# A change to a kernel

A Trainium2 kernel in raw Bass. Each change is traced through the code before it is run; then its result is given, and at the end why.

## The inputs

From the reference program:

~~~python
D_MODEL = 2048
BATCH = 1
SEQ = 512
DEPTH = 1
HEAD_DIM = 128
N_MIX_HEADS = D_MODEL // HEAD_DIM
FOX_HEADS = N_MIX_HEADS // 2
NSA_HEADS = N_MIX_HEADS - FOX_HEADS
NSA_KV_HEADS = 2
NSA_GROUP = NSA_HEADS // NSA_KV_HEADS
N_BRANCH = 3
D_FF = 4 * D_MODEL
ROPE_THETA = 10000.0
Q_BLOCK = 128
CMP_LEN = 32
CMP_STRIDE = 16
CMP_HIDDEN = 2 * HEAD_DIM
SEL_BLOCK = 64
SEL_TOPK = 16
WINDOW = 512
NORM_EPS = 1e-6
ATTN_SCALE = HEAD_DIM ** -0.5
FOX_W = FOX_HEADS * HEAD_DIM
NSA_W = NSA_HEADS * HEAD_DIM
KV_W = NSA_KV_HEADS * HEAD_DIM
IN_SIZES = (FOX_W, FOX_W, FOX_W, FOX_HEADS, NSA_W, KV_W, KV_W, KV_W, KV_W, KV_W, KV_W, N_BRANCH * NSA_HEADS)
D_IN = 3 * FOX_W + FOX_HEADS + NSA_W + 6 * KV_W + N_BRANCH * NSA_HEADS
kernel_name = 'hybrid_fox_nsa_block'
_drawn_inputs = setup_inputs
def setup_inputs(seed: int = 0) -> dict:
    key = jax.random.key(seed)
    ks = jax.random.split(key, 24)
    L = DEPTH
    f32 = jnp.float32
    def nrm(k, shape, scale):
        return jax.random.normal(k, shape, f32) * scale
    return {
        'x': nrm(ks[0], (BATCH, SEQ, D_MODEL), 1.0),
        'c': nrm(ks[1], (BATCH, D_MODEL), 1.0),
        'w_ada': nrm(ks[2], (L, D_MODEL, 6 * D_MODEL), D_MODEL ** -0.5),
        'b_ada': nrm(ks[3], (L, 6 * D_MODEL), 0.02),
        'norm1_g': 1.0 + nrm(ks[4], (L, D_MODEL), 0.05),
        'w_in': nrm(ks[5], (L, D_MODEL, D_IN), D_MODEL ** -0.5),
        'b_forget': jax.random.uniform(ks[6], (L, FOX_HEADS), f32, 1.0, 4.0),
        'fox_q_norm': 1.0 + nrm(ks[7], (L, HEAD_DIM), 0.05),
        'fox_k_norm': 1.0 + nrm(ks[8], (L, HEAD_DIM), 0.05),
        'nsa_q_norm': 1.0 + nrm(ks[9], (L, HEAD_DIM), 0.05),
        'cmp_k_norm': 1.0 + nrm(ks[10], (L, HEAD_DIM), 0.05),
        'slc_k_norm': 1.0 + nrm(ks[11], (L, HEAD_DIM), 0.05),
        'win_k_norm': 1.0 + nrm(ks[12], (L, HEAD_DIM), 0.05),
        'cmp_pe_k': nrm(ks[13], (L, CMP_LEN, HEAD_DIM), 0.2),
        'cmp_w1_k': nrm(ks[14], (L, CMP_LEN * HEAD_DIM, CMP_HIDDEN), (CMP_LEN * HEAD_DIM) ** -0.5),
        'cmp_w2_k': nrm(ks[15], (L, CMP_HIDDEN, HEAD_DIM), CMP_HIDDEN ** -0.5),
        'cmp_pe_v': nrm(ks[16], (L, CMP_LEN, HEAD_DIM), 0.2),
        'cmp_w1_v': nrm(ks[17], (L, CMP_LEN * HEAD_DIM, CMP_HIDDEN), (CMP_LEN * HEAD_DIM) ** -0.5),
        'cmp_w2_v': nrm(ks[18], (L, CMP_HIDDEN, HEAD_DIM), CMP_HIDDEN ** -0.5),
        'w_out': nrm(ks[19], (L, D_MODEL, D_MODEL), D_MODEL ** -0.5),
        'norm2_g': 1.0 + nrm(ks[20], (L, D_MODEL), 0.05),
        'w_up': nrm(ks[21], (L, D_MODEL, D_FF), D_MODEL ** -0.5),
        'w_down': nrm(ks[22], (L, D_FF, D_MODEL), D_FF ** -0.5),
    }
def setup_inputs(seed=0):
    import zlib
    import numpy as np
    out = dict(_drawn_inputs(seed))
    spreads = {}
    factors = {'norm1_g': 4.072,
     'fox_q_norm': 8.0,
     'fox_k_norm': 8.0,
     'nsa_q_norm': 8.0,
     'cmp_k_norm': 8.0,
     'slc_k_norm': 8.0,
     'win_k_norm': 8.0,
     'cmp_pe_k': 8.0,
     'cmp_pe_v': 4.72,
     'norm2_g': 2.743}
    for name, (base, spread) in spreads.items():
        noise = np.random.default_rng([zlib.crc32(name.encode()), seed]).standard_normal(out[name].shape)
        drawn = base * np.exp(spread * noise) if base else spread * noise
        out[name] = jnp.asarray(drawn.astype(out[name].dtype))
    for name, factor in factors.items():
        out[name] = (out[name] * factor).astype(out[name].dtype)
    return out
~~~

## The kernel

This version passes the check below. Parts that the changes do not touch are left out, as marked.

~~~python
from collections import namedtuple
from contextlib import ExitStack
import numpy as np
import concourse.bass as bass
from concourse import mybir
F32 = mybir.dt.float32
F32R = mybir.dt.float32r
ALU = mybir.AluOpType
ACT = mybir.ActivationFunctionType
AX = mybir.AxisListType
ds = bass.ds
class Names:
    pass
P = 128
T = 512
TM = T // P
D = 2048
KT = D // P
HD = 128
FOX = 8
NSA = 8
NG = 2
FF = 4 * D
CMP_LEN, CMP_STRIDE = 32, 16
NCMP = (T - CMP_LEN) // CMP_STRIDE + 1
CW = 32
CMP_HID = 2 * HD
NB_IN = 11
FOX_COLS = 3 * FOX * HD
# ... lines 30 to 35 stand in the diff
NEG = -1e30
C_ID, C_CAUSAL, C_FLAG, C_NFLAG, C_M1, C_M2, C_N1, C_N2, C_END = 0, 128, 256, 300, 344, 352, 360, 361, 362
N_MASK, N_NEG, N_COS, N_SIN, N_END = 0, 512, 1024, 1536, 2048
PAIR_CMP = 2 * NB_IN
PAIR_OUT = PAIR_CMP + 4
PAIR_FF = PAIR_OUT + 8
CHUNKS = 8
PAIR_END = PAIR_FF + 8 * CHUNKS
ROUND_OUT = NB_IN
ROUND_FF = ROUND_OUT + 4
def host_constants():
    p = np.arange(P)[:, None]
    base = np.zeros((P, C_END), np.float32)
    base[:, C_ID:C_ID + P] = np.eye(P)
    base[:, C_CAUSAL:C_CAUSAL + P] = np.where(np.arange(P)[None, :] <= p, 0.0, NEG)
    flag = np.zeros((NB_IN, 4), np.float32)
    flag[[0, 1, 2, 3, 6, 7]] = 1.0
    flag[9:11, 0:2] = 1.0
# ... lines 54 to 63 stand in the diff
    t = m * P + p[:, :, None]
    for g in range(NG):
        see = (n // CW == g) & (n % CW < NCMP) & ((n % CW) * CMP_STRIDE + CMP_LEN - 1 <= t)
        nsa[:, N_MASK + g * 256:N_MASK + (g + 1) * 256] = see.reshape(P, 256)
        nsa[:, N_NEG + g * 256:N_NEG + (g + 1) * 256] = np.where(see, 0.0, NEG).reshape(P, 256)
    half = HD // 2
    inv = np.float32(10000.0) ** (-np.arange(half, dtype=np.float32) / np.float32(half))
    ang = (np.arange(T, dtype=np.float32)[:, None] * inv[None, :]).astype(np.float32)
    cos, sin = np.cos(ang), np.sin(ang)
    cos2 = np.concatenate([cos, cos], 1).reshape(TM, P, HD).transpose(1, 0, 2)
    sin2 = np.concatenate([-sin, sin], 1).reshape(TM, P, HD).transpose(1, 0, 2)
    nsa[:, N_COS:N_COS + 512] = cos2.reshape(P, 512)
    nsa[:, N_SIN:N_SIN + 512] = sin2.reshape(P, 512)
    return base, nsa
def load_unit(sp, s, pair, slot, src, first=False):
    if not first:
        sp.wait_ge(s.w_lo_ready, 2 * pair + slot - 1)
    sp.dma_start(s.w_raw[:, slot], src).then_inc(s.w_landed[slot], 16)
def split_hi(nc, act, s, pair, slot, first=False):
    act.wait_ge(s.w_landed[slot], 16 * (pair + 1))
    if not first:
        act.wait_ge(s.unit_used, 2 * pair + slot - 1)
    nc.scalar.activation(s.w_hi[:, slot], s.w_raw[:, slot], ACT.Copy).then_inc(s.w_hi_ready, 1)
def split_lo(nc, dve, s, pair, slot):
    dve.wait_ge(s.w_hi_ready, 2 * pair + slot + 1)
    nc.vector.tensor_tensor(s.w_lo[:, slot], s.w_raw[:, slot], s.w_hi[:, slot].bitcast(F32),
                            ALU.subtract).then_inc(s.w_lo_ready, 1)
# ... lines 91 to 147 left out
def modulate_vector(nc, dve, s, g, q):
    for e in range(0, 4, 2):
        dve.wait_ge(q.turned, 4 * g + e + 2)
        nc.vector.tensor_scalar(q.tmp[:, e + 1, :], q.banks[(e + 1) % len(q.banks)][:, :], q.a[:, ds(4 * g + e + 1, 1)],
                                q.b[:, ds(4 * g + e + 1, 1)], ALU.mult, ALU.add).then_inc(q.b_done, 1)
        for o in (e, e + 1):
            dve.wait_ge(q.hi, 4 * g + o + 1)
            nc.vector.tensor_tensor(tile(s.act_lo, 4 * g + o), q.tmp[:, o, :], tile(s.act_hi, 4 * g + o).bitcast(F32),
                                    ALU.subtract).then_inc(q.lo, 1)
# ... lines 157 to 175 left out
def phase_start(nc, A, s):
    with ExitStack() as ctx:
        sb = lambda name, shape, dt=F32: ctx.enter_context(nc.sbuf_tensor(name, shape, dt))
        sem = s.sem
# ... lines 180 to 183 left out
        tmp = sb("mod1_tmp", [P, 4, T])
# ... lines 185 to 200 left out
        def _(sp):
            sp.dma_start(s.base[:, :], A.base).then_inc(consts_in, 16)
# ... lines 203 to 235 left out
        def _(pool):
            nc.gpsimd.memset(rows[:, 1, :], 0.0).then_inc(rows_zero, 1)
            nc.gpsimd.memset(s.ones[:, :], 1.0).then_inc(ones_set, 1)
            nc.gpsimd.memset(s.wz[:, KT * NZ:KT * NZ + P], 0.0).then_inc(ones_set, 1)
# ... lines 240 to 280 left out
        def _(dve):
            dve.wait_ge(c_exp, 1)
            nc.vector.tensor_scalar(s.c_col[:, 1, :], s.c_col[:, 0, :], 1.0, None, ALU.add).then_inc(c_ready, 1)
# ... lines 284 to 286 left out
            nc.vector.tensor_tensor(s.c_col[:, 3, :], s.c_col[:, 2, :], s.cols2[:, 0:KT], ALU.mult).then_inc(c_ready, 1)
            nc.vector.tensor_copy(s.ident_bf[:, :], s.ident).then_inc(scaled, 1)
            nc.vector.tensor_copy(s.causal_bf[:, :], s.base[:, C_CAUSAL:C_CAUSAL + P]).then_inc(scaled, 1)
            nc.vector.tensor_scalar(s.fq_gain[:, :], s.cols2[:, 16:17], SCALE, None, ALU.mult).then_inc(scaled, 1)
            dve.wait_ge(c_ready, 3)
            def steps(g, ks):
                for k in ks:
                    dve.wait_ge(ada_in[k % SLOTS], 32 * (2 * g + k // SLOTS + 1))
                    for r in range(2):
                        part, c = acc[:, g % 2], s.c_col[:, 3, 2 * k + r:2 * k + r + 1]
                        if k + r == 0:
                            nc.vector.tensor_scalar(part, ada_raw[:, 0, 0], c, None, ALU.mult).then_inc(ada_used, 1)
                        else:
                            dve.wait_ge(ada_used, 2 * (STEPS * g + k) + r)
                            nc.vector.scalar_tensor_tensor(out=part, in0=ada_raw[:, k % SLOTS, r], scalar=c, in1=part,
                                                           op0=ALU.mult, op1=ALU.add).then_inc(ada_used, 1)
            steps(0, range(3))
            dve.wait_ge(sq_done, TM)
            nc.vector.tensor_scalar(ssq[:, 4:8], ssq[:, 0:4], 1.0 / D, EPS, ALU.mult, ALU.add).then_inc(ms_ready, 1)
# ... lines 306 to 308 left out
            for m in range(TM):
                nc.vector.tensor_scalar(xn[:, m, :], xn[:, m, :], ssq[:, 12 + m:13 + m], None,
                                        ALU.mult).then_inc(xn_ready, 1)
            dve.wait_ge(gains_in, 48)
            nc.vector.tensor_scalar(s.gain_bc[:, 0, :], s.gain_bc[:, 0, :], SCALE, None, ALU.mult).then_inc(scaled, 1)
            steps(0, range(3, STEPS))
            split_lo(nc, dve, s, 0, 0)
            for g in range(4):
# ... lines 317 to 320 left out
                nc.vector.tensor_tensor(s.mod[:, 1, c], s.mb[2][:, 0:4], s.cols1[:, c], ALU.add).then_inc(mod_part, 1)
                nc.vector.tensor_tensor(s.mod[:, 4, c], s.mb[2][:, 4:8], s.cols1[:, KT + 4 * g:KT + 4 * g + 4],
                                        ALU.add).then_inc(mod_part, 1)
                dve.wait_ge(mod_part, 2 * g + 2)
                nc.vector.scalar_tensor_tensor(out=s.mod[:, 0, c], in0=s.mod[:, 4, c], scalar=1.0,
                                               in1=s.cols1[:, 96 + 4 * g:100 + 4 * g], op0=ALU.add,
                                               op1=ALU.mult).then_inc(q.mod_ready, 1)
# ... lines 328 to 337 left out
def phase_project(nc, A, s):
    with ExitStack() as ctx:
        sb = lambda name, shape, dt=F32: ctx.enter_context(nc.sbuf_tensor(name, shape, dt))
        sem = s.sem
# ... lines 342 to 361 left out
        def _(sp):
            for g, sct in enumerate((2, 5)):
                sp.dma_start(s.gate_bc[g][:, :], A.b_ada[0, sct * D:(sct + 1) * D].partition_broadcast(P)).then_inc(bias_in, 16)
            wz = s.wz[:, 0:KT * NZ].rearrange("p (k n) -> p k n", n=NZ)
# ... lines 366 to 380 left out
            def column(i):
                return i * 512 + (i // 6) * FOX
            loads(1, True, first=True)
            sp.dma_start(wz[:, :, 0:FOX], src[:, :, FZ:FZ + FOX]).then_inc(s.wz_in, 16)
            sp.dma_start(wz[:, :, FOX:32], src[:, :, GZ:GZ + 24]).then_inc(s.wz_in, 16)
            sp.dma_start(wz[:, :, 32:NZ], src[:, :, FZ:FZ + FOX]).then_inc(s.wz_in, 16)
# ... lines 387 to 420 left out
        def _(pe):
# ... lines 422 to 438 left out
            for k in range(KT):
                c = slice(k * NZ, k * NZ + P)
# ... lines 441 to 444 left out
        def _(dve):
            def step(j, slot, uses, first):
# ... lines 447 to 450 left out
                nc.vector.scalar_tensor_tensor(out=sct, in0=ada_raw[:, slot, :], scalar=s.c_col[:, 3, ds(j % KT, 1)],
                                               in1=sct, op0=ALU.mult, op1=ALU.add).then_inc(ada_used, 1)
# ... lines 453 to 457 left out
            def statistics(i):
                for m in range(TM):
                    dve.wait_ge(squared, 4 * i + m + 1)
                    nc.vector.tensor_reduce(st[:, 0, 4 * m:4 * m + 4],
                                            sq[m % 2][:, :].rearrange("p (h d) -> p h d", h=4),
                                            AX.X, ALU.add).then_inc(summed, 1)
                dve.wait_ge(summed, 4 * i + 4)
                nc.vector.tensor_scalar(st[:, 1, :], st[:, 0, :], 1.0 / HD, EPS, ALU.mult, ALU.add).then_inc(ms, 1)
# ... lines 466 to 469 left out
                flag = s.base[:, ds(C_FLAG + 4 * i, 4)].unsqueeze(1).broadcast_to([P, TM, 4])
                nflag = s.base[:, ds(C_NFLAG + 4 * i, 4)].unsqueeze(1).broadcast_to([P, TM, 4])
                nc.vector.tensor_tensor(r, r, flag, ALU.mult).then_inc(rstd, 1)
                dve.wait_ge(rstd, 3 * i + 2)
                nc.vector.tensor_tensor(r, r, nflag, ALU.add).then_inc(rstd, 1)
                dve.wait_ge(rstd, 3 * i + 3)
                for m in range(TM):
                    v = stage[:, m, :].rearrange("p (h d) -> p h d", h=4)
                    nc.vector.tensor_tensor(v, v, st[:, 3, 4 * m:4 * m + 4].unsqueeze(2).broadcast_to([P, 4, HD]),
                                            ALU.mult).then_inc(normed, 1)
# ... lines 480 to 484 left out
            nc.vector.tensor_tensor(wz_lo[:, :], s.wz[:, 0:ZW], wz_hi[:, :].bitcast(F32), ALU.subtract).then_inc(wzl, 1)
# ... lines 486 to 490 left out
            for e, sct in enumerate(SUMS_ORDER):
                for n in range(4):
                    dve.wait_ge(sum_ready, 4 * e + n + 1)
                    part = slice(n * 512, (n + 1) * 512)
                    if e < 2:
                        nc.vector.tensor_tensor(s.gate_bc[e][:, part], s.mb[n % 2][:, :], s.gate_bc[e][:, part],
                                                ALU.add).then_inc(sum_read, 1)
                    else:
                        nc.vector.tensor_tensor(ada_raw[:, e % 2, part].rearrange("p (k c) -> p k c", k=4),
                                                s.mb[n % 2][:, :].rearrange("p (k c) -> p k c", k=4),
                                                s.ident.unsqueeze(1).broadcast_to([P, 4, P]), ALU.mult).then_inc(sum_read, 1)
            work(SUMS_BLOCK, False, units=(3, 4))
            dve.wait_ge(sum_read, 16)
            for e in range(2):
                nc.vector.tensor_reduce(s.mod[:, 4 + e, :], ada_raw[:, e, :].rearrange("p (k c) -> p k c", k=KT), AX.X,
                                        ALU.add).then_inc(col_done, 1)
            statistics(SUMS_BLOCK)
            work(SUMS_BLOCK + 1, False)
            dve.wait_ge(col_done, 2)
            nc.vector.tensor_tensor(s.mod[:, 3, :], s.mod[:, 4, :], s.cols1[:, 3 * KT:4 * KT], ALU.add).then_inc(col_done, 1)
            nc.vector.tensor_tensor(s.mod[:, 5, :], s.mod[:, 5, :], s.cols1[:, 4 * KT:5 * KT], ALU.add).then_inc(col_done, 1)
            dve.wait_ge(col_done, 4)
            nc.vector.scalar_tensor_tensor(out=s.mod[:, 2, :], in0=s.mod[:, 5, :], scalar=1.0,
                                           in1=s.cols1[:, 112:128], op0=ALU.add, op1=ALU.mult).then_inc(col_done, 1)
            statistics(SUMS_BLOCK + 1)
        @block.gpsimd
        def _(pool):
            nc.gpsimd.memset(acc[:, :, :], 0.0).then_inc(acc_zero, 1)
            with pool.Fori(0, NB_IN) as i:
                for m in range(TM):
                    pool.wait_ge(normed, 4 * i + m + 1)
                    pool.dma_start(s.proj[ds(i, 1), m].rearrange("o p n -> (o p) n"), stage[:, m, :]).then_inc(stored[m], 16)
            for m in range(TM):
                pool.wait_ge(stored[m], 16 * NB_IN)
def phase_compress(nc, A, s):
    with ExitStack() as ctx:
        sb = lambda name, shape, dt=F32: ctx.enter_context(nc.sbuf_tensor(name, shape, dt))
# ... lines 528 to 533 stand in the diff
        xb = sb("xb", [P, XW])
# ... lines 535 to 541 stand in the diff
        zeroed = sem("wz_zero")
        z_sums, kc_in = s.z_sums, s.kcv_in
        zs, za, gtr, g_ready = sem("z_vector"), sem("z_scalar"), sem("gates_turned"), s.gates_ready
        ktr, ktr_read, x_ready, xh, xl = sem("kcv_turned"), sem("kcv_read"), sem("xb_ready"), sem("xb_hi_ready"), sem("xb_lo_ready")
        h_exp, h_vec, h_tr, h_trr = sem("hid_exp"), sem("hid_vec"), sem("hid_turned"), sem("hid_turned_read")
        k2, k2s, k2v, k2t, k2r = sem("cmp_out"), sem("cmp_out_sq"), sem("cmp_out_vec"), sem("cmp_out_turned"), s.cmp_ready
        hfree = sem("hid_free")
        block = ctx.enter_context(nc.Block())
        @block.sync
        def _(sp):
            sp.wait_ge(zeroed, 3)
            sp.dma_start(zb[0:FOX, :], A.b_forget.rearrange("l h -> h l")).then_inc(zb_in, 16)
            sp.dma_start(zb[32:NZ, :], A.b_forget.rearrange("l h -> h l")).then_inc(zb_in, 16)
            for kv, w in enumerate((A.cmp_w2_k, A.cmp_w2_v)):
                sp.dma_start(w2[:, kv], w.rearrange("l (k p) n -> p (l k) n", p=P)).then_inc(w2_in, 16)
            load_unit(sp, s, PAIR_CMP + 1, 1, w_cmp_unit(A.cmp_w1_k, 3))
# ... lines 558 to 563 stand in the diff
            nc.gpsimd.memset(xb[:, :], 0.0).then_inc(zeroed, 1)
            nc.gpsimd.memset(kst[:, :], 0.0).then_inc(zeroed, 1)
        @block.tensor
        def _(pe):
            pe.wait_ge(kc_in, 64)
            for e in range(4):
                if e >= 2:
                    pe.wait_ge(ktr_read, e - 1)
                for m in range(TM):
                    mm = nc.tensor.transpose(s.mb[1 + e % 2][:, m * P:(m + 1) * P], kcv[:, m, e * HD:(e + 1) * HD], s.ident)
                mm.then_inc(ktr, 1)
            pe.wait_ge(ktr_read, 4)
            def hidden_unit(kv, u):
                pair, slot = PAIR_CMP + 2 * kv + u // 2, u % 2
                pe.wait_ge(s.w_lo_ready, 2 * pair + slot + 1)
                wh = s.w_hi[:, slot].rearrange("p a (b n) -> p (a b) n", b=2)
                wl = s.w_lo[:, slot].rearrange("p a (b n) -> p (a b) n", b=2)
                for e in range(8):
                    l = 8 * u + e
                    c = slice(l * 64, l * 64 + P)
                    mm = three_products(nc, s.mb[2 + kv][:, 0:256], xb_hi[:, c], xb_lo[:, c],
                                        wh[:, e, :], wl[:, e, :], l == 0, l == CMP_LEN - 1)
# ... lines 586 to 591 left out
            def second_layer(kv):
                pe.wait_ge(h_trr, kv + 1)
                pe.wait_ge(w2_in, 32)
                for c in range(2):
                    mm = nc.tensor.matmul(s.gb[kv][0:64, 0:HD], hidT[:, c, :], w2[:, kv, c, :], start=c == 0, stop=c == 1)
# ... lines 597 to 609 left out
            pe.wait_ge(zs, 5)
            for m in range(TM):
                mm = nc.tensor.transpose(s.mb[0][:, m * NZ:(m + 1) * NZ], z[:, 3, m * P:(m + 1) * P], s.ident[0:NZ, 0:NZ])
# ... lines 613 to 616 left out
        def _(act):
# ... lines 618 to 623 left out
            act.wait_ge(zs, 1)
# ... lines 625 to 635 left out
            def read_hidden(kv):
                act.wait_ge(h_tr, kv + 1)
                nc.scalar.activation(hidT[:, :, :], s.mb[1][:, 0:P].rearrange("p (c n) -> p c n", c=2), ACT.Copy).then_inc(h_trr, 1)
# ... lines 639 to 642 left out
            act.wait_ge(zs, 2)
# ... lines 644 to 662 left out
        def _(dve):
            def windows(kv):
                xv = xb[:, 0:CMP_LEN * 64].rearrange("p (l g n) -> p l g n", g=NG, n=CW)
                for g in range(NG):
                    src = kcvT[:, 2 * kv + g, :].rearrange("p (n b) -> p b n", b=CMP_STRIDE)
                    for a in range(2):
                        pe_l = s.cols2[:, 22 + 32 * kv + 16 * a:22 + 32 * kv + 16 * a + 16]
                        nc.vector.tensor_tensor(xv[:, 16 * a:16 * a + 16, g, 0:NCMP], src[:, :, a:a + NCMP],
                                                pe_l.unsqueeze(2).broadcast_to([P, 16, NCMP]), ALU.add).then_inc(x_ready, 1)
# ... lines 672 to 675 left out
            nc.vector.tensor_tensor(xb_lo[:, :], xb[:, :], xb_hi[:, :].bitcast(F32), ALU.subtract).then_inc(xl, 1)
# ... lines 677 to 682 left out
            nc.vector.tensor_scalar(z[:, 0, :], s.mb[0][0:NZ, :], zb[:, :], None, ALU.add).then_inc(zs, 1)
# ... lines 684 to 686 left out
            nc.vector.tensor_scalar(z[:, 2, :], z[:, 2, :], 1.0, None, ALU.add).then_inc(zs, 1)
            nc.vector.tensor_scalar(z[:, 3, :], z[:, 3, :], 1.0, None, ALU.add).then_inc(zs, 1)
            dve.wait_ge(zs, 3)
            nc.vector.tensor_scalar(z[:, 4, :], z[:, 0, :], 0.0, None, ALU.min).then_inc(zs, 1)
            split_lo(nc, dve, s, PAIR_CMP + 2, 0)
            dve.wait_ge(xh, 2)
            nc.vector.tensor_tensor(xb_lo[:, :], xb[:, :], xb_hi[:, :].bitcast(F32), ALU.subtract).then_inc(xl, 1)
            def silu(kv):
                dve.wait_ge(h_exp, 2 * kv + 2)
                nc.vector.tensor_scalar(hid[:, 2, :], hid[:, 1, :], 1.0, None, ALU.add).then_inc(h_vec, 1)
                dve.wait_ge(h_vec, 3 * kv + 1)
                nc.vector.reciprocal(hid[:, 4, :], hid[:, 2, :]).then_inc(h_vec, 1)
                dve.wait_ge(h_vec, 3 * kv + 2)
                nc.vector.tensor_tensor(hid[:, 3, :], hid[:, 0, :], hid[:, 4, :], ALU.mult).then_inc(h_vec, 1)
            split_lo(nc, dve, s, PAIR_CMP + 2, 1)
            silu(0)
            nc.vector.reciprocal(z[:, 3, :], z[:, 3, :]).then_inc(zs, 1)
            split_lo(nc, dve, s, PAIR_CMP + 3, 0)
            dve.wait_ge(za, 4)
            dve.wait_ge(zs, 5)
            nc.vector.tensor_tensor(z[:, 4, :], z[:, 4, :], z[:, 1, :], ALU.subtract).then_inc(zs, 1)
            nc.vector.memset(z[:, 2, :], 1.0).then_inc(zs, 1)
            split_lo(nc, dve, s, PAIR_CMP + 3, 1)
# ... lines 710 to 723 stand in the diff
            nc.vector.tensor_copy(s.gates[:, :, :], s.mb[0][:, 0:TM * NZ].rearrange("p (m n) -> p m n", m=TM)).then_inc(g_ready, 1)
ORDER = (0, 1, 3, 2)
def item_scores(nc, pe, s, a, I, at, qT, kT, aux, early):
    n = ORDER[at]
    w = (n + 1) * P
    if not early:
        pe.wait_ge(a.p_ready, I - 1)
    bank = s.gb[at % 2]
    nc.tensor.matmul(bank[:, n * P:w], s.ident_bf[:, :], s.causal_bf[:, :], start=True, stop=False, skip_group_check=True)
    if aux is not None:
        nc.tensor.matmul(bank[:, 0:w], aux[:, n * P:(n + 1) * P], s.auxR[:, 0:w], start=False, stop=False,
                         skip_group_check=True)
    nc.tensor.matmul(bank[:, 0:w], qT[:, n * P:(n + 1) * P], kT(w), start=False, stop=True,
                     skip_group_check=True).then_inc(a.s_done, 1)
def item_max(nc, dve, s, a, I, at):
    dve.wait_ge(a.s_done, I + 1)
    nc.vector.tensor_reduce(a.nmax[:, at:at + 1], s.gb[at % 2][:, 0:(ORDER[at] + 1) * P], AX.X, ALU.max,
                            negate=True).then_inc(a.max_ready, 1)
def item_exp(nc, act, s, a, I, at, early):
    w = (ORDER[at] + 1) * P
    act.wait_ge(a.max_ready, I + 1)
# ... lines 745 to 753 left out
def item_normalise(nc, dve, s, a, I, at, gate):
    dve.wait_ge(a.r_ready, 2 * I + 2)
    part = a.p[:, at, 0:(ORDER[at] + 1) * P]
    if gate is None:
        nc.vector.tensor_scalar(part, part, a.rinv[:, 1, at:at + 1], None, ALU.mult).then_inc(a.pn_ready, 1)
    else:
        nc.vector.tensor_scalar(part, part, a.rinv[:, 1, at:at + 1], gate(ORDER[at]), ALU.mult, ALU.mult).then_inc(a.pn_ready, 1)
# ... lines 761 to 780 left out
def attention_state(nc, s, sb, sem, tag):
    a = Names()
    a.p = s.w_raw[:, 1]
    a.pT = sb(tag + "pT", [P, 2, T])
# ... lines 785 to 790 left out
def sparse_state(ctx, nc, s):
    sb = lambda name, shape, dt=F32: ctx.enter_context(nc.sbuf_tensor(name, shape, dt))
    sem = s.sem
    q = Names()
    q.tabs = sb("nsa_tabs", [P, N_END])
    q.cos = q.tabs[:, N_COS:N_COS + 512].rearrange("p (m d) -> p m d", m=TM)
    q.sin = q.tabs[:, N_SIN:N_SIN + 512].rearrange("p (m d) -> p m d", m=TM)
    q.raw, q.gained_x, q.roped_x = (sb("nsa_" + name, [P, 2, TM, HD]) for name in ("raw", "gained_x", "roped_x"))
    q.ra, q.rb = sb("rope_a", [P, TM, HD]), sb("rope_b", [P, TM, HD])
    q.kT = sb("nsa_kT", [P, 2 * NG, T])
    q.tabs_in, q.q_in, q.k_in = sem("nsa_tabs_in"), [sem(f"nsa_q_in{i}") for i in range(2)], sem("nsa_k_in")
    q.gained, q.roped, q.r_a, q.r_b = sem("nsa_gained"), sem("nsa_roped"), sem("rope_a_done"), sem("rope_b_done")
    return q
def rope(nc, pool, q, t, e):
    x = q.gained_x
    pool.wait_ge(q.gained, t + 1)
    nc.gpsimd.tensor_tensor(q.ra[:, :, :], x[:, e], q.cos, ALU.mult).then_inc(q.r_a, 1)
    nc.gpsimd.tensor_tensor(q.rb[:, :, 0:64], x[:, e, :, 64:HD], q.sin[:, :, 0:64], ALU.mult).then_inc(q.r_b, 1)
    nc.gpsimd.tensor_tensor(q.rb[:, :, 64:HD], x[:, e, :, 0:64], q.sin[:, :, 64:HD], ALU.mult).then_inc(q.r_b, 1)
    pool.wait_ge(q.r_a, t + 1)
    pool.wait_ge(q.r_b, 2 * t + 2)
    nc.gpsimd.tensor_tensor(q.roped_x[:, e], q.ra[:, :, :], q.rb[:, :, :], ALU.add).then_inc(q.roped, 1)
NK = 2 * NG
def phase_fox(nc, A, s):
    with ExitStack() as ctx:
        sb = lambda name, shape, dt=F32: ctx.enter_context(nc.sbuf_tensor(name, shape, dt))
# ... lines 817 to 826 stand in the diff
        @block.sync
        def _(sp):
            def load(j, e, first=False):
                for x in range(3):
                    if not first and x == 0:
                        sp.wait_ge(turned, 2 * (2 * j + e) - 2)
                    if not first and x == 2:
                        sp.wait_ge(a.pv_done, 4 * (2 * j + e) - 4)
                    src = s.proj[ds(2 * x + j // 2, 1), :, :, ds((j % 2) * 256 + e * HD, HD)]
                    sp.dma_start(raw[:, e, x], src.rearrange("o m p d -> p (o m) d")).then_inc(
                        (v_landed if x == 2 else landed)[e], 16)
            def load_key(j):
                sp.dma_start(q.raw[:, 1], s.proj[ds(9 + j // NG, 1), :, :, ds((j % NG) * HD, HD)].rearrange(
                    "o m p d -> p (o m) d")).then_inc(q.k_in, 16)
            load(0, 0, True)
            load_key(0)
            sp.dma_start(q.tabs[:, :], A.nsa_tabs).then_inc(q.tabs_in, 16)
            load(0, 1, True)
            sp.dma_start(q.raw[:, 0], s.proj[6, :, :, 0:HD].rearrange("m p d -> p m d")).then_inc(q.q_in[0], 16)
            with sp.Fori(1, PAIRS) as j:
                load(j, 0)
                sp.wait_ge(q.gained, j)
# ... lines 849 to 851 left out
        def _(pool):
            pool.wait_ge(q.tabs_in, 16)
            def gain(t, e, row):
                nc.gpsimd.tensor_tensor(q.gained_x[:, e], q.raw[:, e], s.gain_bc[:, ds(row, 1), :].broadcast_to([P, TM, HD]),
                                        ALU.mult).then_inc(q.gained, 1)
# ... lines 857 to 879 left out
        def _(pe):
            def pair(j, first, last):
                for e in range(2):
                    h = 2 * j + e
                    start = first and e == 0
                    for n in range(TM):
                        I = 4 * h + n
                        if n == 0:
                            pe.wait_ge(turned_read, 2 * h + 2)
                            pe.wait_ge(aux_ready, h + 1)
                        item_scores(nc, pe, s, a, I, n, qkT[:, e, 0], lambda w: qkT[:, e, 1, 0:w], aux[:, e], start and n < 2)
                        if n >= 2 or not start:
                            item_turn(nc, pe, s, a, I - 2, (n - 2) % 4, start and n < 4)
                        if n == 3:
                            if not first:
                                pe.wait_ge(a.o_lo, h - 1)
                            pe.wait_ge(v_landed[e], 16 * (j + 1))
                            item_values(nc, pe, s, a, I - 3, 0, raw[:, e, 2], s.mb[e], True)
                        elif not start:
                            item_values(nc, pe, s, a, I - 3, n + 1, raw[:, 1 - e, 2], s.mb[1 - e], False)
                        if n == 1 and not (last and e == 1):
                            if e == 1:
                                pe.wait_ge(key_read, j + 1)
                            turn_qk(pe, j + e, 1 - e)
                        if n == 3 and e == 0:
                            pe.wait_ge(turned_read, 2 * h + 4)
                            pe.wait_ge(q.roped, j + 1)
                            for m in range(TM):
# ... lines 908 to 913 stand in the diff
            pair(PAIRS - 1, False, True)
            END = 4 * FOX
            item_turn(nc, pe, s, a, END - 2, 2, False)
            item_values(nc, pe, s, a, END - 3, 1, raw[:, 1, 2], s.mb[1], False)
            item_turn(nc, pe, s, a, END - 1, 3, False)
            for n in (2, 3):
                item_values(nc, pe, s, a, END - 4 + n, n, raw[:, 1, 2], s.mb[1], False)
        @block.scalar
        def _(act):
            def read_qk(h, e):
                for x in range(2):
                    act.wait_ge(turned, 2 * h + x + 1)
                    if not isinstance(h, int) or h >= 2:
                        act.wait_ge(a.s_done, 4 * h - 4)
                    nc.scalar.activation(qkT[:, e, x], s.mb[2 + x][:, :], ACT.Copy,
                                         scale=s.fq_gain[:, :] if x == 0 else s.cols2[:, 17:18]).then_inc(turned_read, 1)
            def o_hi(h, e):
                act.wait_ge(a.pv_done, 4 * h + 4)
                nc.scalar.activation(s.act_hi[:, ds(h, 1), :].rearrange("p o t -> p (o t)"), s.mb[e][:, :],
                                     ACT.Copy).then_inc(a.o_hi, 1)
            def pair(j, first, last):
                for e in range(2):
                    h = 2 * j + e
                    start = first and e == 0
                    for n in range(TM):
                        item_exp(nc, act, s, a, 4 * h + n, n, start)
                        if n >= 2 or not start:
                            item_copy(nc, act, s, a, 4 * h + n - 2, (n - 2) % 4, start)
                        if n == 2 and not (last and e == 1):
                            read_qk(h + 1, 1 - e)
                        if n == 3 and not start:
                            o_hi(h - 1, 1 - e)
                        if n == 0 and e == 1:
                            act.wait_ge(key_turned, j + 1)
                            nc.scalar.activation(tile(q.kT, j), s.mb[3][:, :], ACT.Copy).then_inc(key_read, 1)
            read_qk(0, 0)
            pair(0, True, False)
            with act.Fori(1, PAIRS - 1) as j:
                pair(j, False, False)
            pair(PAIRS - 1, False, True)
            for n in (2, 3):
                item_copy(nc, act, s, a, 4 * FOX - 4 + n, n, False)
            o_hi(FOX - 1, 1)
        @block.vector
        def _(dve):
# ... lines 959 to 966 stand in the diff
                                        s.act_hi[:, ds(h, 1), :].rearrange("p o t -> p (o t)").bitcast(F32),
                                        ALU.subtract).then_inc(a.o_lo, 1)
            def pair(j, first, last):
                for e in range(2):
                    h = 2 * j + e
                    start = first and e == 0
                    for n in range(TM):
                        I = 4 * h + n
                        item_max(nc, dve, s, a, I, n)
                        if n >= 1 or not start:
                            item_reciprocal(nc, dve, s, a, I - 1, (n - 1) % 4)
                            item_normalise(nc, dve, s, a, I - 1, (n - 1) % 4, None)
                        if n == 0 and not (first and e < 2) and not (isinstance(h, int) and h < 2):
                            o_lo(h - 2, e)
# ... lines 981 to 986 stand in the diff
                pair(j, False, False)
            pair(PAIRS - 1, False, True)
            item_reciprocal(nc, dve, s, a, 4 * FOX - 1, 3)
            item_normalise(nc, dve, s, a, 4 * FOX - 1, 3, None)
            for e in range(2):
                o_lo(FOX - 2 + e, e)
def phase_nsa(nc, A, s):
    with ExitStack() as ctx:
        sb = lambda name, shape, dt=F32: ctx.enter_context(nc.sbuf_tensor(name, shape, dt))
        sem = s.sem
        q = s.sparse
        tabs, nq, qn, qr = q.tabs, q.raw, q.gained_x, q.roped_x
        kT = q.kT[:, :, :].rearrange("p (b g) t -> p b g t", g=NG)
        vv = sb("nsa_v", [P, 2, 2, TM, HD])
        qT = sb("nsa_qT", [P, 2, T])
        qrT = sb("nsa_qrT", [P, 2, T])
        pcw = sb("cmp_p", [P, 2, (TM + 1) * 64])
        pc = pcw[:, :, 0:TM * 64].rearrange("p e (m n) -> p e m n", m=TM)
        cst = sb("cmp_stats", [P, 4, TM])
        pcT = sb("cmp_pT", [64, 2, T])
        a = attention_state(nc, s, sb, sem, "nsa_")
# ... lines 1008 to 1128 left out
        def _(act):
# ... lines 1130 to 1143 left out
            def o_hi(h, e):
                act.wait_ge(a.pv_done, 8 * h + 8)
                nc.scalar.activation(s.act_hi[:, ds(FOX + h, 1), :].rearrange("p o t -> p (o t)"), s.mb[e][:, :],
# ... lines 1147 to 1180 left out
        def _(dve):
            def gain(h, e, uses):
# ... lines 1183 to 1185 left out
                nc.vector.tensor_tensor(qn[:, e], nq[:, e], s.gain_bc[:, 0:1, :].broadcast_to([P, TM, HD]),
                                        ALU.mult).then_inc(gained, 1)
            def table(at, j):
                return tabs[:, ds(at + 256 * (j // 2), 256)].rearrange("p (m n) -> p m n", m=TM)
            def cmp_masked(h, e, j):
                dve.wait_ge(c_s, h + 1)
                nc.vector.tensor_tensor(pc[:, e], s.mb[2][:, 0:256].rearrange("p (m n) -> p m n", m=TM),
                                        table(N_NEG, j), ALU.add).then_inc(c_v, 1)
                dve.wait_ge(c_v, C_V * h + 1)
                nc.vector.tensor_reduce(cst[:, 0, :], pc[:, e], AX.X, ALU.max).then_inc(c_m, 1)
            def cmp_shifted(h, e):
                dve.wait_ge(c_m, h + 1)
                nc.vector.tensor_tensor(pc[:, e], pc[:, e], cst[:, 0, :].unsqueeze(2).broadcast_to([P, TM, 64]),
                                        ALU.subtract).then_inc(c_v, 1)
            def cmp_sum(h, e, j):
                dve.wait_ge(c_e, h + 1)
                nc.vector.tensor_tensor(pc[:, e], pc[:, e], table(N_MASK, j), ALU.mult).then_inc(c_v, 1)
                dve.wait_ge(c_v, C_V * h + 3)
                nc.vector.tensor_reduce(cst[:, 1, :], pc[:, e], AX.X, ALU.add).then_inc(c_v, 1)
            def cmp_factor(h):
# ... lines 1206 to 1210 left out
                nc.vector.tensor_tensor(cst[:, 3, :], cst[:, 2, :], s.gates[:, :, ds(FOX + 3 * h, 1)].rearrange(
                    "p m o -> p (m o)"), ALU.mult).then_inc(c_v, 1)
            def cmp_normalise(h, e):
                dve.wait_ge(c_v, C_V * h + 5)
                nc.vector.tensor_tensor(pc[:, e], pc[:, e], cst[:, 3, :].unsqueeze(2).broadcast_to([P, TM, 64]),
                                        ALU.mult).then_inc(c_v, 1)
            c_m, c_r = sem("cmp_max"), sem("cmp_r")
            def o_lo(h, e):
                dve.wait_ge(a.o_hi, h + 1)
                nc.vector.tensor_tensor(s.act_lo[:, ds(FOX + h, 1), :].rearrange("p o t -> p (o t)"), s.mb[e][:, :],
                                        s.act_hi[:, ds(FOX + h, 1), :].rearrange("p o t -> p (o t)").bitcast(F32),
                                        ALU.subtract).then_inc(a.o_lo, 1)
            def gate(h, br):
                return lambda n: s.gates[:, n, ds(FOX + 3 * h + 1 + br, 1)]
# ... lines 1225 to 1264 left out
def phase_out(nc, A, s):
    with ExitStack() as ctx:
        gated = s.gated
        sem = s.sem
# ... lines 1269 to 1305 left out
        def _(dve):
            def body(n, first):
                for u in range(1, 5):
                    split_lo(nc, dve, s, PAIR_OUT + 2 * n + u // 2, u % 2)
                for m in range(TM):
# ... lines 1311 to 1313 left out
                    nc.vector.tensor_tensor(gated[:, m % 2, :], s.gb[m][:, :], s.gate_bc[0][:, ds(n * 512, 512)],
                                            ALU.mult).then_inc(s.bank_free, 1)
# ... lines 1316 to 1319 left out
        def _(pool):
            pool.wait_ge(x_in, 64)
            with pool.Fori(0, 4) as n:
                for m in range(TM):
                    pool.wait_ge(s.bank_free, 4 * (ROUND_OUT + n) + m + 1)
                    part = s.x2[:, m, ds(n * 512, 512)]
                    nc.gpsimd.tensor_tensor(part, part, gated[:, m % 2, :], ALU.add).then_inc(added, 1)
def phase_norm2(nc, A, s):
    with ExitStack() as ctx:
        sb = lambda name, shape, dt=F32: ctx.enter_context(nc.sbuf_tensor(name, shape, dt))
        sem = s.sem
# ... lines 1331 to 1370 left out
        def _(dve):
            nc.vector.tensor_reduce(st[:, 0, :], s.ssq2[:, :, :], AX.X, ALU.add).then_inc(ms_ready, 1)
            dve.wait_ge(ms_ready, 1)
            nc.vector.tensor_scalar(st[:, 1, :], st[:, 0, :], 1.0 / D, EPS, ALU.mult, ALU.add).then_inc(ms_ready, 1)
# ... lines 1375 to 1377 left out
            def normalise(g):
                for m in (0, 1):
                    nc.vector.tensor_scalar(xn[:, m, g * 512:(g + 1) * 512], s.x2[:, m, g * 512:(g + 1) * 512],
                                            st[:, 3, m:m + 1], None, ALU.mult).then_inc(xn_vector, 1)
# ... lines 1382 to 1387 left out
def phase_mlp(nc, A, s):
    with ExitStack() as ctx:
        sb = lambda name, shape, dt=F32: ctx.enter_context(nc.sbuf_tensor(name, shape, dt))
        sem = s.sem
        u_hi, u_lo = sb("u_hi", [P, 8, T], F32R), sb("u_lo", [P, 8, T], F32R)
# ... lines 1393 to 1474 left out
        def _(dve):
            def lo(t, b, m):
                dve.wait_ge(hi_n, t + 1)
                nc.vector.tensor_tensor(tile(u_lo, 4 * b + m), squ[:, m % 2, :], tile(u_hi, 4 * b + m).bitcast(F32),
                                        ALU.subtract).then_inc(lo_n, 1)
            def up(c, b, first=False):
                for m in range(4):
# ... lines 1482 to 1485 left out
                    nc.vector.tensor_tensor(squ[:, m % 2, :], relu[:, m % 2, :], relu[:, m % 2, :], ALU.mult).then_inc(sq_n, 1)
# ... lines 1487 to 1492 left out
            def gate(c, n, first=False):
                for m in range(TM):
# ... lines 1495 to 1498 left out
                    nc.vector.tensor_tensor(gated[:, m % 2, :], s.gb[m][:, :], s.gate_bc[1][:, ds(n * 512, 512)],
                                            ALU.mult).then_inc(s.bank_free, 1)
# ... lines 1501 to 1524 left out
        def _(pool):
            with pool.Fori(0, CHUNKS) as c:
                with pool.Fori(0, 4) as n:
                    for m in range(TM):
                        pool.wait_ge(s.bank_free, 4 * (ROUND_FF + 6 * c + 2 + n) + m + 1)
                        part = s.x2[:, m, ds(n * 512, 512)]
                        nc.gpsimd.tensor_tensor(part, part, gated[:, m % 2, :], ALU.add).then_inc(added, 1)
def build(nc, A):
    with ExitStack() as ctx:
        sb = lambda name, shape, dt=F32: ctx.enter_context(nc.sbuf_tensor(name, shape, dt))
        sem = lambda name: ctx.enter_context(nc.semaphore(name))
        s = Names()
        s.sem = sem
        s.act_hi, s.act_lo = sb("act_hi", [P, KT, T], F32R), sb("act_lo", [P, KT, T], F32R)
        s.w_raw = sb("w_raw", [P, 2, 4, 512])
        s.w_hi, s.w_lo = sb("w_hi", [P, 2, 4, 512], F32R), sb("w_lo", [P, 2, 4, 512], F32R)
        s.base = sb("base_consts", [P, C_END])
        s.ident = s.base[:, C_ID:C_ID + P]
        s.ones = sb("ones", [P, P])
        s.ident_bf, s.causal_bf = sb("ident_bf", [P, P], mybir.dt.bfloat16), sb("causal_bf", [P, P], mybir.dt.bfloat16)
        s.cols1, s.cols2 = sb("cols1", [P, P]), sb("cols2", [P, P])
        s.c_col = sb("c_col", [P, 4, KT])
# ... lines 1547 to 1553 stand in the diff
        s.mb = [ctx.enter_context(nc.psum_tensor(f"misc_bank{m}", [P, 512], F32)) for m in range(4)]
        s.w_landed = [sem(f"w_landed{i}") for i in range(2)]
        s.w_hi_ready, s.w_lo_ready, s.unit_used = sem("w_hi_ready"), sem("w_lo_ready"), sem("unit_used")
        s.bank_done, s.bank_free = sem("bank_done"), sem("bank_free")
        s.wz, s.wz_in = sb("narrow_columns", [P, 2 * 512]), sem("wz_in")
        s.gated = s.wz[:, :].rearrange("p (e n) -> p e n", e=2)
        s.ssq2 = sb("ssq2", [P, TM, 4])
        s.proj_stored = [sem(f"proj_stored{m}") for m in range(TM)]
        s.gates_ready, s.cmp_ready = sem("gates_ready"), sem("cmp_ready")
        s.proj = nc.dram_tensor("proj", [NB_IN, TM, P, 512], F32).ap()
        phase_start(nc, A, s)
        with nc.sbuf_tensor("gate2_bc", [P, D], F32) as gate2:
            with nc.sbuf_tensor("gate1_bc", [P, D], F32) as gate1:
                s.gate_bc = [gate1, gate2]
                with ExitStack() as narrow:
                    s.wz_hi, s.wz_lo = (narrow.enter_context(nc.sbuf_tensor(name, [P, ZW], F32R)) for name in ("wz_hi", "wz_lo"))
                    s.ada_raw = narrow.enter_context(nc.sbuf_tensor("ada2_raw", [P, 2, D], F32))
                    s.kcv_in, s.z_sums = sem("kcv_in"), sem("z_sums")
                    phase_project(nc, A, s)
                    phase_compress(nc, A, s)
                with ExitStack() as sparse:
                    s.sparse, s.key_read = sparse_state(sparse, nc, s), sem("nsa_key_read")
                    phase_fox(nc, A, s)
                    phase_nsa(nc, A, s)
                with nc.sbuf_tensor("x2", [P, TM, D], F32) as x2:
# ... lines 1579 to 1585 left out
def kernel(**inputs):
# ... lines 1587 to 1589 left out
    base, nsa_tabs = host_constants()
    arrays = {name: np.ascontiguousarray(inputs[name]) for name in INPUTS}
    arrays["base"], arrays["nsa_tabs"] = base, nsa_tabs
    fields = {name: nc.dram_tensor("in_" + name, a.shape, mybir.dt.from_np(a.dtype), kind="ExternalInput").ap()
              for name, a in arrays.items()}
    fields["out"] = nc.dram_tensor("out", (1, T, D), F32, kind="ExternalOutput").ap()
# ... lines 1596 to 1599 left out
~~~

## The check

Each version is built for the chip and then run in the instruction-level simulator with its race detector on. The run must end, and the outputs must be finite and agree with the reference within bounds. A version can fail by a data race, a semaphore race, a deadlock, NaN or inf, wrong values, a read of memory that it has not written, or a refusal by the build. The simulator fills memory that was never written with NaN and refuses most reads of bytes that still belong to an earlier tile. The race detector takes semaphore waits and drains, with what follows from them, as order. Queue order serves between TensorE's matmuls and transposes, except in the row-tile case below; on another engine it does not order a compute instruction's write after an earlier compute instruction's read, whatever the distance. It also counts as data races, when nothing orders them, two engines on one PSUM bank and 32-partition quadrant, reads included; two matmuls from different row tiles of one tiling mode into one bank and quadrant; and two Pool instructions in which different Q7 cores both read or both write the same 16 partitions, the cores being counted from each operand's start partition. A wait on an engine's compute instruction covers its earlier compute instructions. Most reads of SBUF or PSUM bytes last written under another tensor's name are refused, padding included.

## Change 1, to the kernel above

~~~diff
--- before.py
+++ after.py
@@ -30,6 +30,7 @@
 FZ = FOX_COLS
 GZ = FZ + FOX + 5 * 512
 NZ = 40
+ND = 3 * NZ
 ZW = KT * NZ + P
 EPS = 1e-6
 SCALE = HD ** -0.5
@@ -54,10 +55,11 @@
     base[:, C_FLAG:C_FLAG + 44] = flag.reshape(1, 44)
     base[:, C_NFLAG:C_NFLAG + 44] = 1.0 - flag.reshape(1, 44)
     h = np.arange(FOX)[None, :]
-    base[:, C_M1:C_M1 + FOX] = p == h
-    base[:, C_M2:C_M2 + FOX] = -1.0 * (p == 32 + h)
-    base[:, C_N1] = p[:, 0] >= 32
-    base[:, C_N2] = p[:, 0] < FOX
+    row = np.where(p < ND, p % NZ, -1)
+    base[:, C_M1:C_M1 + FOX] = row == h
+    base[:, C_M2:C_M2 + FOX] = -1.0 * (row == 32 + h)
+    base[:, C_N1] = row[:, 0] >= 32
+    base[:, C_N2] = (row[:, 0] >= 0) & (row[:, 0] < FOX)
     nsa = np.zeros((P, N_END), np.float32)
     m = np.arange(TM)[None, :, None]
     n = np.arange(NG * CW)[None, None, :]
@@ -528,6 +530,7 @@
         sem = s.sem
         zb = sb("z_bias", [NZ, 1])
         z = sb("z", [NZ, 5, T])
+        parts = sb("decay_parts", [NZ, 3, T], mybir.dt.bfloat16)
         kcv = s.ada_raw[:, 0, :].rearrange("p (m n) -> p m n", m=TM)
         kcvT = s.ada_raw[:, 1, :].rearrange("p (e t) -> p e t", e=4)
         XW = CMP_LEN * 64 + 64
@@ -535,7 +538,7 @@
         xb_hi, xb_lo = sb("xb_hi", [P, XW], F32R), sb("xb_lo", [P, XW], F32R)
         w2 = sb("w2", [P, 2, 2, HD])
         hid = sb("hid", [64, 5, CMP_HID])
-        hidT = sb("hidT", [P, 2, 64])
+        hidT = kcv[:, 1, 0:P].rearrange("p (c n) -> p c n", c=2)
         kn = kcv[0:64, 0, 0:2 * HD].rearrange("p (e d) -> p e d", e=2)
         kst = sb("cmp_kst", [64, 4])
         zb_in, w2_in = sem("zb_in"), sem("w2_in")
@@ -558,6 +561,10 @@
             for u in range(4):
                 load_unit(sp, s, PAIR_CMP + 2 + u // 2, u % 2, w_cmp_unit(A.cmp_w1_v, u))
             load_unit(sp, s, PAIR_OUT, 0, w_out_unit(A, 0, 0))
+            sp.wait_ge(zs, 13)
+            for part in range(3):
+                sp.dma_start(s.decay[part * NZ:(part + 1) * NZ, :], parts[:, part, :]).then_inc(s.decay_in, 16)
+            sp.wait_ge(s.decay_in, 48)
         @block.gpsimd
         def _(pool):
             nc.gpsimd.memset(zb[:, :], 0.0).then_inc(zeroed, 1)
@@ -710,14 +717,18 @@
             dve.wait_ge(k2s, 2)
             nc.vector.tensor_scalar(kst[:, 1:2], kst[:, 0:1], 1.0 / HD, EPS, ALU.mult, ALU.add).then_inc(k2v, 1)
             dve.wait_ge(zs, 7)
-            nc.vector.tensor_tensor_scan(s.cum[:, :], z[:, 2, :], z[:, 4, :], 0.0, ALU.mult, ALU.add).then_inc(zs, 1)
+            nc.vector.tensor_tensor_scan(z[:, 0, :], z[:, 2, :], z[:, 4, :], 0.0, ALU.mult, ALU.add).then_inc(zs, 1)
             dve.wait_ge(k2s, 3)
             nc.vector.reciprocal(kst[:, 3:4], kst[:, 2:3]).then_inc(k2v, 1)
             dve.wait_ge(k2v, 2)
             nc.vector.tensor_scalar(kn[:, 1, :], kn[:, 0, :], kst[:, 3:4], None, ALU.mult).then_inc(k2v, 1)
-            dve.wait_ge(zs, 8)
-            nc.vector.tensor_scalar(s.auxR[:, :], s.cum[:, :], s.base[0:NZ, C_N1:C_N1 + 1], s.base[0:NZ, C_N2:C_N2 + 1],
-                                    ALU.mult, ALU.add).then_inc(zs, 1)
+            left = (z[:, 0, :], z[:, 1, :])
+            for part in range(3):
+                dve.wait_ge(zs, 8 + 2 * part)
+                nc.vector.tensor_copy(parts[:, part, :], left[part % 2]).then_inc(zs, 1)
+                if part < 2:
+                    dve.wait_ge(zs, 9 + 2 * part)
+                    nc.vector.tensor_tensor(left[1 - part % 2], left[part % 2], parts[:, part, :], ALU.subtract).then_inc(zs, 1)
             split_lo(nc, dve, s, PAIR_OUT, 0)
             silu(1)
             dve.wait_ge(gtr, 1)
@@ -817,10 +828,11 @@
         sem = s.sem
         raw = sb("fox_raw", [P, 2, 3, TM, HD])
         qkT = sb("fox_qkT", [P, 2, 2, T])
-        aux = sb("fox_aux", [NZ, 2, T])
+        aux = sb("fox_aux", [ND, 2, T], mybir.dt.bfloat16)
         a = attention_state(nc, s, sb, sem, "fox_")
         landed, v_landed = [sem(f"fox_qk_landed{i}") for i in range(2)], [sem(f"fox_v_landed{i}") for i in range(2)]
         turned, turned_read, aux_ready = sem("fox_qk_turned"), sem("fox_qk_read"), sem("fox_aux_ready")
+        auxR_ready = sem("auxR_ready")
         q, key_turned, key_read = s.sparse, sem("nsa_key_turned"), s.key_read
         PAIRS = FOX // 2
         block = ctx.enter_context(nc.Block())
@@ -908,6 +920,7 @@
                                 mm = nc.tensor.transpose(s.mb[3][:, m * P:(m + 1) * P], q.roped_x[:, 1, m, :], s.ident)
                             mm.then_inc(key_turned, 1)
             turn_qk(pe, 0, 0)
+            pe.wait_ge(auxR_ready, 1)
             pair(0, True, False)
             with pe.Fori(1, PAIRS - 1) as j:
                 pair(j, False, False)
@@ -959,8 +972,8 @@
             def make_aux(h, e):
                 if not isinstance(h, int) or h >= 2:
                     dve.wait_ge(a.s_done, 4 * h - 4)
-                nc.vector.tensor_scalar(aux[:, e, :], s.cum[:, :], s.base[0:NZ, ds(C_M1 + h, 1)],
-                                        s.base[0:NZ, ds(C_M2 + h, 1)], ALU.mult, ALU.add).then_inc(aux_ready, 1)
+                nc.vector.tensor_scalar(aux[:, e, :], s.decay[:, :], s.base[0:ND, ds(C_M1 + h, 1)],
+                                        s.base[0:ND, ds(C_M2 + h, 1)], ALU.mult, ALU.add).then_inc(aux_ready, 1)
             def o_lo(h, e):
                 dve.wait_ge(a.o_hi, h + 1)
                 nc.vector.tensor_tensor(s.act_lo[:, ds(h, 1), :].rearrange("p o t -> p (o t)"), s.mb[e][:, :],
@@ -981,6 +994,9 @@
                         if n == 2:
                             if not (last and e == 1):
                                 make_aux(h + 1, 1 - e)
+            dve.wait_ge(s.decay_in, 48)
+            nc.vector.tensor_scalar(s.auxR[:, :], s.decay[:, :], s.base[0:ND, C_N1:C_N1 + 1], s.base[0:ND, C_N2:C_N2 + 1],
+                                    ALU.mult, ALU.add).then_inc(auxR_ready, 1)
             make_aux(0, 0)
             pair(0, True, False)
             with dve.Fori(1, PAIRS - 1) as j:
@@ -1547,7 +1563,8 @@
         s.mod = sb("mod", [P, 6, KT])
         s.fq_gain = sb("fq_gain", [P, 1])
         s.gain_bc = sb("gain_bc", [P, 3, HD])
-        s.cum, s.auxR = sb("cum", [NZ, T]), sb("auxR", [NZ, T])
+        s.decay, s.auxR = (sb(name, [ND, T], mybir.dt.bfloat16) for name in ("decay", "auxR"))
+        s.decay_in = sem("decay_in")
         s.gates = sb("gates", [P, TM, NZ])
         s.kcT, s.vc = sb("kcT", [P, 64]), sb("vc", [64, HD])
         s.gb = [ctx.enter_context(nc.psum_tensor(f"gemm_bank{m}", [P, 512], F32)) for m in range(4)]
~~~

### Trace

1. The hunks, in order.
   - `ND = 3 * NZ` gives 120.
   - The mask columns C_M1, C_M2, C_N1 and C_N2 of `base` now repeat every 40 rows up to row 120.
   - `parts` [40,3,512] bf16 is added in the compress phase.
   - `hidT` becomes a view of `kcv`, which is `s.ada_raw[:, 0]`.
   - SP gains a wait on `zs` 13, three SBUF-to-SBUF DMAs and a wait on `s.decay_in` 48.
   - The scan now writes `z[:, 0, :]`, a three-part split follows it, and the old `auxR` op goes.
   - Fox `aux` becomes [120,2,512] bf16, with a new semaphore `auxR_ready`, one PE wait, and `make_aux` reading `s.decay`.
   - The `auxR` op moves to fox's DVE.
   - `cum` and `auxR` become `decay` and `auxR` in bf16, with semaphore `decay_in`.

2. Masks. For p = 0..119, `row = p % 40`; for p ≥ 120 it is -1. For head h, M1 is 1 at rows h, 40+h and 80+h, and M2 is -1 at 32+h, 72+h and 112+h. N1 is 1 where row is 32..39, and N2 where row is 0..7. The product over the 120 rows is the sum of three parts of cum[h,t] minus the sum of three parts of cum[32+h,j]. Rows 8..31 of each part have M1 = M2 = 0 and N1 = N2 = 0, so they add finite zeros. The old sum is reproduced.

3. Precision. Does bf16 lose the decay? Each copy rounds to bf16 and `left` keeps the remainder in fp32. Three 8-bit significands cover about 24 bits. `aux` and `auxR` hold only a part, 1, -1 or 0, all exact in bf16. Products accumulate in fp32 in PSUM, so the values hold.

4. `zs` counts. The printed increments are: z0 add 1, z2 + 1 gives 2, z3 + 1 gives 3, min 4, reciprocal 5, subtract 6, memset 7. The kept `dve.wait_ge(zs, 7)` agrees. The scan makes 8. Part 0 waits 8 and its copy makes 9; it waits 9 and its subtract into z1 makes 10. Part 1 waits 10 and its copy makes 11; it waits 11 and its subtract into z0 makes 12. Part 2 waits 12 and its copy makes 13. SP's `sp.wait_ge(zs, 13)` is therefore met exactly by the last copy.

5. Overwriting z0 and z1. Does a reader remain? On DVE, z0 is read by the min (4) and z1 by the subtract (6), and the wait on 7 precedes the scan. On ACT the reading lines are partly left out. However, DVE waits `za` 4 before the subtract, and that subtract consumes ACT's z1 result; z3's use before its reciprocal likewise follows ACT's output. In the second round z0 is written at 12, its last reader being the subtract counted as 10, which a wait covers. z1 is written at 10 after the wait for 9. PE transposes only `z[:, 3]`. The scan accumulates in fp32 and writes fp32, and all its operands start at partition 0.

6. `hidT`. Its bytes are columns 512..639 of `ada_raw` slot 0. `kn` uses columns 0..255 on 64 partitions, and `kcvT` is slot 1, so nothing overlaps. The old contents are read by PE transposes counted on `ktr`. ACT writes `hidT` only after `act.wait_ge(h_tr, kv + 1)`, a later PE increment that covers them. PE itself waited `kc_in` 64, so the DMA write is ordered before too. PE reads after `h_trr`. The tensor is the same `ada_raw`, so the name check is satisfied. Shape [128,2,64] matches both users.

7. Space in compress, bytes per partition. The activations take 65536 and the weights 49152, giving 114688. `base` 1448, `ones` 512, bf16 pair 512, `cols` 1024, `c_col` 256, `mod` 384, `fq_gain` 4, `gain_bc` 1536, `decay` and `auxR` 2048, `gates` 640, `kcT` and `vc` 768, `wz` 4096 and `ssq2` 64 bring it to 127980. Two gates of 8192 give 144364; `wz_hi` and `wz_lo` 6144 give 150508; `ada_raw` 16384 gives 166892. In the phase: `zb` 4, `z` 10240, `parts` 3072, three `xb` of 8448, `w2` 2048, `hid` 5120 and `kst` 16 give 212736. The Trainium skill puts usable space at about 208 KiB, leaving very little. Rounding `base`, `fq_gain`, `zb` and `kst` to 32 bytes adds 96, and it still fits. Keeping the 512-byte `hidT` would have overshot. This is narrow but inside. Fox's `aux` shrinks by 2048, and its persistent tensors shrink too.

8. The DMAs. `parts[:, part, :]` is 40 partitions of 512 bf16 elements, going to rows 0, 40 and 80 of `decay` in the same dtype. No cast is needed, so the SP queue may carry them. They share one semaphore, but only the full total of 48 is waited for, so partial counts cannot mislead. The end wait also holds SP in the phase until `parts` has been read, so its bytes are not reused early.

9. Could SP's new wait stall the weights? `load_unit(sp, s, PAIR_OUT, 0, ...)` is issued before it, needing `w_lo_ready` 51, which is met by `split_lo(PAIR_CMP + 3, 0)`. DVE does that split before the scan. DVE's later `split_lo(PAIR_OUT, 0)` needs that load, already issued. The chain to `zs` 13 needs `k2s` from ACT and nothing behind SP's new wait. No cycle shows.

10. Fox. DVE waits `decay_in` 48, writes `auxR`, then runs `make_aux(0, 0)`; both read `decay`, which is already landed. PE waits `auxR_ready` 1 before `pair(0, ...)`, and `aux_ready` per head as before. `auxR` is never rewritten, and `aux` keeps its `s_done` wait of 4h - 4 for reuse: head 2 waits 4, after head 0's four items. `tensor_scalar` takes bf16 data with two fp32 [120,1] scalars, and these share a dtype.

11. The matmul. `aux` and `auxR` are both bf16 with K = 120 from partition 0, between a K = 128 bf16 and a K = 128 fp32 matmul into one bank. The causal matmul's `start=True` still opens the group. K = 120 spans all four row groups, so no separate row tile arises.

12. Weighing. No fault stands. The riskiest new accesses are the cross-partition DMAs into `decay`, closed by `sp.wait_ge(zs, 13)` and `dve.wait_ge(s.decay_in, 48)`; the residual risk is the narrow margin. The forecast is a pass.

Verdict before the run: it passes the check (chance of passing: 86 in 100).

### Result

The version passed the check.

## Why change 1 passed

A near version failed with a data race:

~~~text
RaceCondition: Single-core race (core 0)
WRITE(fox_raw) without proper synchronization with prior op READ(decay_parts) that updates decay_in to 16, but this WRITE only waited on decay_in >= 0. Both are SDMA packets (numbered per (queue, engine) ring, over the whole run, in the order their producers registered them): prior is packets on HWDGE queue of SP (qSPDynamicHW) engines 0,1,2,3,4,5,6,7,8,9 (#212 on engine 0); current is packets on HWDGE queue of SP (qSPDynamicHW) engines 0,1,2,3,4,5,6,7,8,9,10,11,12,13,14,15 (#215 on engine 0): the two DMAs spray these bytes over their engines differently (or the simulator does not know which e [cut]
[cut]
~~~

From that version to this one:

~~~diff
--- before.py
+++ after.py
@@ -565,4 +565,5 @@
             for part in range(3):
                 sp.dma_start(s.decay[part * NZ:(part + 1) * NZ, :], parts[:, part, :]).then_inc(s.decay_in, 16)
+            sp.wait_ge(s.decay_in, 48)
         @block.gpsimd
         def _(pool):
~~~

The easiest place to break is the lifetime of `parts`. It belongs to the compress phase's `ExitStack`, yet SP's three DMAs into `s.decay` read it asynchronously at the end of SP's block. The next phase allocates `raw` ("fox_raw"), and its first SP load, `load(0, 0, True)`, skips its waits. The line that keeps it right is SP's `sp.wait_ge(s.decay_in, 48)`, three DMAs at 16 each, before SP leaves the phase.

The near version differs by that line alone. Its message pairs WRITE(fox_raw) with READ(decay_parts), the read whose completion takes `decay_in` to 16, so the first of the three, and says the write waited only on `decay_in` >= 0. Fox's `dve.wait_ge(s.decay_in, 48)` holds DVE, not SP.

Being on one SP queue gives no order here. The message puts the read on engines 0 to 9 (40 partitions) and the write on 0 to 15. The Trainium skill's DMA page says nothing orders DMAs across the 16 engines; the full completion semaphore does. The rule thus comes from the message and that page. What the near version would corrupt on a chip is not run.

The trace in hindsight. The forecast was right. Step 8 decided it: the end wait "holds SP in the phase until `parts` has been read, so its bytes are not reused early", which is what the near run shows, though the step did not name `fox_raw` as the new owner. Step 12 names only the `zs` 13 and DVE waits, which guard the DMAs' reads of `parts` after DVE's copies and DVE's reads of `decay`; the SP wait of step 8 guards the bytes of `parts` against reuse.

Recounted: space 212736 of about 208 KiB, `zs` 13, `w_lo_ready` 51, `hidT` at columns 512 to 639.

The pass settles the narrow margin, the `hidT` reuse and the absence of a cycle. Steps 5, 6 and 9 rested partly on left-out ACT and PE lines.

To carry over. When a change adds a DMA that reads a phase-local buffer near the end of the phase, check that some engine waits for its full completion count before the next phase's DMAs can write those bytes; a consumer's wait on another engine in the next phase, with nothing leading from it to the engine that issues the write, does not do it, nor does the shared queue where the two DMAs spread the bytes over its engines differently.
